# A change to a kernel

A Trainium2 kernel in Tile. Each change is traced through the code before it is run; then its result is given, and at the end why.

## The reference

~~~python
import math
import jax, jax.numpy as jnp
from jax import lax
import numpy as np
D_MODEL = 1024
BATCH = 1
SEQ = 1024
DEPTH = 2
D_MIX = D_MODEL
DN_HEADS = 4
DN_HEAD_DIM = 128
DN_WIDTH = DN_HEADS * DN_HEAD_DIM
DN_CONV = 4
CHUNK = 64
SC_WIDTH = D_MIX - DN_WIDTH
SC_GROUPS = 4
SC_GROUP_DIM = SC_WIDTH // SC_GROUPS
SC_CONV = 3
D_FF = ((8 * D_MODEL + 3 * 256 - 1) // (3 * 256)) * 256
W_IN_COLS = 4 * DN_WIDTH + 2 * DN_HEADS + 3 * SC_WIDTH
EPS = 1e-6
kernel_name = 'hybrid_gdn_shortconv_swiglu'
def rms_norm(x, gain):
    xf = x.astype(jnp.float32)
    y = xf * lax.rsqrt(jnp.mean(xf * xf, axis=-1, keepdims=True) + EPS)
    return (y * gain.astype(jnp.float32)).astype(x.dtype)
def l2_normalize(x):
    return x * lax.rsqrt(jnp.sum(x * x, axis=-1, keepdims=True) + EPS)
def causal_depthwise_conv(x, w):
    K = w.shape[0]
    T = x.shape[1]
    xp = jnp.pad(x, ((0, 0), (K - 1, 0), (0, 0)))
    y = xp[:, 0:T, :] * w[0]
    for j in range(1, K):
        y = y + xp[:, j:j + T, :] * w[j]
    return y
def chunk_gated_delta_rule(q, k, v, g, beta):
    Bsz, T, H, DK = q.shape
    DV = v.shape[-1]
    C = CHUNK
    N = T // C
    q = q * (DK ** -0.5)
    def to_chunks(t):
        return t.reshape(Bsz, N, C, H, t.shape[-1]).transpose(0, 3, 1, 2, 4)
    q, k, v = to_chunks(q), to_chunks(k), to_chunks(v)
    g = jnp.cumsum(g.reshape(Bsz, N, C, H).transpose(0, 3, 1, 2), axis=-1)
    beta = beta.reshape(Bsz, N, C, H).transpose(0, 3, 1, 2)
    causal = jnp.tril(jnp.ones((C, C), dtype=bool))
    strict = jnp.tril(jnp.ones((C, C), dtype=bool), -1)
    decay = jnp.exp(jnp.where(causal, g[..., :, None] - g[..., None, :], -jnp.inf))
    k_beta = k * beta[..., None]
    v_beta = v * beta[..., None]
    lower = jnp.where(strict, jnp.einsum('bhncd,bhnmd->bhncm', k_beta, k) * decay, 0.0)
    a_mat = lower + jnp.eye(C, dtype=jnp.float32)
    rhs = jnp.concatenate([v_beta, k_beta * jnp.exp(g)[..., None]], axis=-1)
    sol = lax.linalg.triangular_solve(a_mat, rhs, left_side=True, lower=True, unit_diagonal=True)
    u, w = sol[..., :DV], sol[..., DV:]
    qk = jnp.einsum('bhncd,bhnmd->bhncm', q, k) * decay
    q_dec = q * jnp.exp(g)[..., None]
    k_dec = k * jnp.exp(g[..., -1:] - g)[..., None]
    g_last = jnp.exp(g[..., -1])
    def step(S, xs):
        qk_i, q_dec_i, k_dec_i, u_i, w_i, gl_i = xs
        v_new = u_i - jnp.einsum('bhck,bhkv->bhcv', w_i, S)
        o_i = jnp.einsum('bhck,bhkv->bhcv', q_dec_i, S) + jnp.einsum('bhcm,bhmv->bhcv', qk_i, v_new)
        S = S * gl_i[..., None, None] + jnp.einsum('bhck,bhcv->bhkv', k_dec_i, v_new)
        return S, o_i
    xs = (jnp.moveaxis(qk, 2, 0), jnp.moveaxis(q_dec, 2, 0), jnp.moveaxis(k_dec, 2, 0),
          jnp.moveaxis(u, 2, 0), jnp.moveaxis(w, 2, 0), jnp.moveaxis(g_last, 2, 0))
    S0 = jnp.zeros((Bsz, H, DK, DV), dtype=jnp.float32)
    _, o = lax.scan(step, S0, xs)
    return o.transpose(1, 0, 3, 2, 4).reshape(Bsz, T, H, DV)
def hybrid_layer(x, norm1_g, w_in, dn_conv_w, dn_a_log, dn_dt_bias, dn_norm_g,
                 sc_conv_w, sc_norm_g, w_out, norm2_g, ffn_w_gate, ffn_w_up, ffn_w_down):
    Bsz, T, _ = x.shape
    h = rms_norm(x, norm1_g)
    proj = h @ w_in
    o1 = 3 * DN_WIDTH
    o2 = o1 + DN_WIDTH
    o3 = o2 + DN_HEADS
    o4 = o3 + DN_HEADS
    qkv, z, b_in, a_in, sc_in = proj[..., :o1], proj[..., o1:o2], proj[..., o2:o3], proj[..., o3:o4], proj[..., o4:]
    qkv = jax.nn.silu(causal_depthwise_conv(qkv, dn_conv_w)).astype(jnp.float32)
    q = l2_normalize(qkv[..., :DN_WIDTH].reshape(Bsz, T, DN_HEADS, DN_HEAD_DIM))
    k = l2_normalize(qkv[..., DN_WIDTH:2 * DN_WIDTH].reshape(Bsz, T, DN_HEADS, DN_HEAD_DIM))
    v = qkv[..., 2 * DN_WIDTH:].reshape(Bsz, T, DN_HEADS, DN_HEAD_DIM)
    beta = jax.nn.sigmoid(b_in.astype(jnp.float32))
    g = -jnp.exp(dn_a_log.astype(jnp.float32)) * jax.nn.softplus(
        a_in.astype(jnp.float32) + dn_dt_bias.astype(jnp.float32))
    o_dn = chunk_gated_delta_rule(q, k, v, g, beta)
    zf = z.astype(jnp.float32).reshape(Bsz, T, DN_HEADS, DN_HEAD_DIM)
    o_dn = (o_dn * lax.rsqrt(jnp.mean(o_dn * o_dn, axis=-1, keepdims=True) + EPS)
            * dn_norm_g.astype(jnp.float32) * jax.nn.silu(zf))
    o_dn = o_dn.reshape(Bsz, T, DN_WIDTH).astype(x.dtype)
    gate_b, gate_c, hv = sc_in[..., :SC_WIDTH], sc_in[..., SC_WIDTH:2 * SC_WIDTH], sc_in[..., 2 * SC_WIDTH:]
    y = gate_b * causal_depthwise_conv(gate_c * hv, sc_conv_w)
    yf = y.astype(jnp.float32).reshape(Bsz, T, SC_GROUPS, SC_GROUP_DIM)
    yf = yf * lax.rsqrt(jnp.mean(yf * yf, axis=-1, keepdims=True) + EPS)
    o_sc = (yf * sc_norm_g.astype(jnp.float32).reshape(SC_GROUPS, SC_GROUP_DIM)).reshape(Bsz, T, SC_WIDTH).astype(x.dtype)
    x = x + jnp.concatenate([o_dn, o_sc], axis=-1) @ w_out
    h2 = rms_norm(x, norm2_g)
    x = x + (jax.nn.silu(h2 @ ffn_w_gate) * (h2 @ ffn_w_up)) @ ffn_w_down
    return x
def setup_inputs(seed: int = 0) -> dict:
    key = jax.random.key(seed)
    ks = jax.random.split(key, 16)
    f32 = jnp.float32
    def nrm(k, shape, scale):
        return jax.random.normal(k, shape, f32) * scale
    def gain(k, shape):
        return 1.0 + 0.02 * jax.random.normal(k, shape, f32)
    x = nrm(ks[0], (BATCH, SEQ, D_MODEL), 1.0)
    norm1_g = gain(ks[1], (DEPTH, D_MODEL))
    w_in = nrm(ks[2], (DEPTH, D_MODEL, W_IN_COLS), D_MODEL ** -0.5)
    dn_conv_w = nrm(ks[3], (DEPTH, DN_CONV, 3 * DN_WIDTH), DN_CONV ** -0.5)
    dn_a_log = jnp.log(jax.random.uniform(ks[4], (DEPTH, DN_HEADS), f32, 1.0, 16.0))
    dt = jnp.exp(jax.random.uniform(ks[5], (DEPTH, DN_HEADS), f32, math.log(1e-3), math.log(1e-1)))
    dn_dt_bias = dt + jnp.log(-jnp.expm1(-dt))
    dn_norm_g = gain(ks[6], (DEPTH, DN_HEAD_DIM))
    sc_conv_w = nrm(ks[7], (DEPTH, SC_CONV, SC_WIDTH), SC_CONV ** -0.5)
    sc_norm_g = gain(ks[8], (DEPTH, SC_WIDTH))
    w_out = nrm(ks[9], (DEPTH, D_MIX, D_MODEL), D_MIX ** -0.5)
    norm2_g = gain(ks[10], (DEPTH, D_MODEL))
    ffn_w_gate = nrm(ks[11], (DEPTH, D_MODEL, D_FF), D_MODEL ** -0.5)
    ffn_w_up = nrm(ks[12], (DEPTH, D_MODEL, D_FF), D_MODEL ** -0.5)
    ffn_w_down = nrm(ks[13], (DEPTH, D_FF, D_MODEL), D_FF ** -0.5)
    final_norm_g = gain(ks[14], (D_MODEL,))
    return {'x': x, 'norm1_g': norm1_g, 'w_in': w_in, 'dn_conv_w': dn_conv_w,
            'dn_a_log': dn_a_log, 'dn_dt_bias': dn_dt_bias, 'dn_norm_g': dn_norm_g,
            'sc_conv_w': sc_conv_w, 'sc_norm_g': sc_norm_g, 'w_out': w_out,
            'norm2_g': norm2_g, 'ffn_w_gate': ffn_w_gate, 'ffn_w_up': ffn_w_up,
            'ffn_w_down': ffn_w_down, 'final_norm_g': final_norm_g}
def reference(x, norm1_g, w_in, dn_conv_w, dn_a_log, dn_dt_bias, dn_norm_g, sc_conv_w,
              sc_norm_g, w_out, norm2_g, ffn_w_gate, ffn_w_up, ffn_w_down, final_norm_g):
    for l in range(DEPTH):
        x = hybrid_layer(x, norm1_g[l], w_in[l], dn_conv_w[l], dn_a_log[l], dn_dt_bias[l],
                         dn_norm_g[l], sc_conv_w[l], sc_norm_g[l], w_out[l], norm2_g[l],
                         ffn_w_gate[l], ffn_w_up[l], ffn_w_down[l])
    return rms_norm(x, final_norm_g)
_drawn_inputs = setup_inputs
def setup_inputs(seed=0):
    import zlib
    import numpy as np
    out = dict(_drawn_inputs(seed))
    spreads = {}
    factors = {'dn_norm_g': 5.197, 'sc_norm_g': 3.296, 'norm2_g': 3.07, 'final_norm_g': 2.871}
    for name, (base, spread) in spreads.items():
        noise = np.random.default_rng([zlib.crc32(name.encode()), seed]).standard_normal(out[name].shape)
        drawn = base * np.exp(spread * noise) if base else spread * noise
        out[name] = __import__('jax').numpy.asarray(drawn.astype(out[name].dtype))
    for name, factor in factors.items():
        out[name] = (out[name] * factor).astype(out[name].dtype)
    return out
~~~

## The kernel

This version passes the check below. Parts that the changes do not touch are left out, as marked.

~~~python
from contextlib import ExitStack
import concourse.bass as bass
import concourse.tile as tile
from concourse import mybir
from concourse.masks import make_identity
from concourse._compat import with_exitstack
F32 = mybir.dt.float32
F32R = mybir.dt.float32r
I32 = mybir.dt.int32
AF = mybir.ActivationFunctionType
ALU = mybir.AluOpType
AX = mybir.AxisListType
PSUM = bass.MemoryType.PSUM
DRAM = bass.MemoryType.DRAM
P = 128
T = 1024
D = 1024
KD = D // P
HALF = 512
NH = 4
NC = T // P
DFF = 2816
# ... lines 23 to 34 stand in the diff
GJ = 3
NG = 3
def dram_ap(t, offset, dims):
    a = t[:]
    return bass.AP(a.tensor, a.offset + offset, dims)
@with_exitstack
def tile_hybrid(ctx, tc, x, norm1_g, w_in, dn_conv_w, dn_a_log, dn_dt_bias, dn_norm_g,
# ... lines 42 to 44 left out
    V, S, G, PE = nc.vector, nc.scalar, nc.gpsimd, nc.tensor
    dma = nc.sync.dma_start
    DEPTH = norm1_g.shape[0]
    const = ctx.enter_context(tc.tile_pool(name="const", bufs=1))
    ring = ctx.enter_context(tc.tile_pool(name="ring", bufs=4))
    hpool = ctx.enter_context(tc.tile_pool(name="hpool", bufs=NHB))
    wp = ctx.enter_context(tc.tile_pool(name="wp", bufs=1))
# ... lines 52 to 58 stand in the diff
        if tag == "h":
            return hpool.tile([P, HALF], dt, tag=tag, name=name)
        if tag == "pre":
            t = prep_.tile([P, 16 + HALF], dt, tag=tag, name=name)
            return t[0:shape[0], 0:shape[-1]] if len(shape) == 2 else t[:, 0:HALF].rearrange("p (c i) -> p c i", i=shape[-1])
        return wp.tile(list(shape), dt, tag=tag, bufs=SB[tag], name=name)
    def ps_(tag, name, shape=(P, HALF)):
        return pp.tile(list(shape), F32, tag=tag, bufs=PS[tag], name=name)
    dram = ctx.enter_context(tc.tile_pool(name="dram", bufs=1, space=DRAM))
    ident = const.tile([P, P], F32, name="ident")
# ... lines 69 to 73 left out
    G.affine_select(out=tri, in_=tri, compare_op=ALU.is_ge, fill=0.0, base=0,
                    pattern=[[1, P]], channel_multiplier=-1)
# ... lines 76 to 81 left out
    def c_norm1(l, k):
        return cst1[:, l * 8 + k:l * 8 + k + 1]
# ... lines 84 to 95 left out
    xd = dram.tile([P, KD, T], F32, name="xd")
# ... lines 97 to 126 left out
    def split_w(view, name, kd=KD, w=P, eng=None, tags=None):
        raw = ring.tile([P, kd, w], F32, tag="raw", bufs=3, name=f"raw_{name}")
        dma(raw, view)
        return split_raw(raw, name, eng, tags)
    def split_raw(raw, name, eng=None, tags=None):
        if tags:
            hi, lo = [sb(t, f"{p}_{name}", list(raw.shape), F32R) for t, p in zip(tags, ("hi", "lo"))]
        else:
            hi = ring.tile(list(raw.shape), F32R, tag="whi", bufs=3, name=f"hi_{name}")
            lo = ring.tile(list(raw.shape), F32R, tag="wlo", bufs=3, name=f"lo_{name}")
# ... lines 137 to 147 stand in the diff
        m = sm.tile([P, 4], F32, tag="rr", bufs=2, name=f"rr_{name}")
        V.tensor_scalar(m, ssq, 1.0 / D, EPS, ALU.mult, ALU.add)
        y = sm.tile([P, 4], F32, tag="rowr", bufs=4, name=f"rowr_{name}")
        V.tensor_copy(y, rsqrt(m, [P, 4], name, stream))
        return y
    def make_h(xs, r, gain, bc, name):
        for c in range(4):
            PE.matmul(bc[:, c * P:(c + 1) * P], lhsT=r[:, c:c + 1].broadcast_to([P, P]), rhs=ident,
                      start=True, stop=True)
        res = []
        for k in range(KD):
            hi, lo = hpair(name, k)
            t = sb("z", f"ht_{name}_{k}")
            V.scalar_tensor_tensor(t, xs(k), gain(k), bc, ALU.mult, ALU.mult)
            S.copy(hi, t)
            (G if k % 2 else V).tensor_tensor(lo, t, hi.bitcast(F32), ALU.subtract)
            res.append((hi, lo))
# ... lines 165 to 171 stand in the diff
        key = (l, name)
        if key not in pre_w:
            pre_w[key] = split_w(w_in[l][:, c0:c0 + w].rearrange("(k p) c -> p k c", p=P), name, w=w)
        return pre_w.pop(key)
    def w_in_early(l):
# ... lines 177 to 183 stand in the diff
        def split():
            both = sm.tile([P, KD, 16], F32R, tag="w_ba", bufs=1, name=f"w_ba{l}")
            S.copy(both[:, :, 0:8], raw)
            G.tensor_tensor(both[:, :, 8:16], raw, both[:, :, 0:8].bitcast(F32), ALU.subtract)
            pre_w[l, "ba"] = both
            for t, name, eng in raws:
                pre_w[l, name] = split_raw(t, name, eng)
        return split
    st1 = sb("rr0", "st1", (n_st1, P))
# ... lines 193 to 199 stand in the diff
    dma(st1[0:DEPTH * 8, :], norm1_g.rearrange("l (k p) -> (l k) p", p=P))
    dma(st1[DEPTH * 8:DEPTH * 16, :], norm2_g.rearrange("l (k p) -> (l k) p", p=P))
    dma(st1[DEPTH * 16:, :], dn_conv_w.rearrange("l j (c p) -> (l j c) p", p=P))
    dma(st2[0:DEPTH, :], dn_norm_g)
    dma(st2[DEPTH:DEPTH * 13, :], sc_conv_w.rearrange("l j (c p) -> (l j c) p", p=P))
# ... lines 205 to 208 left out
    xp = [[None, None] for _ in range(4)]
    for c in range(4):
        for kk in range(2):
            xp[c][kk] = sb(("k", "q")[kk], f"xp_{c}_{kk}")
            dma(xp[c][kk], x[0, HALF + c * P:HALF + (c + 1) * P, kk * HALF:(kk + 1) * HALF])
# ... lines 214 to 227 stand in the diff
    for st, cst, n in ((st1, cst1, n_st1), (st2, cst2, n_st2)):
        ps = ps_("aux", "cps")
        PE.transpose(ps[:, :n], st, ident[:n, :n])
        V.tensor_copy(cst, ps[:, :n])
    split_early()
# ... lines 233 to 254 stand in the diff
    for t in yd + wd:
        dma(full_ap(t), zero)
    for l in range(DEPTH):
        if True:
            w_l = w_in[l]
            hs = [h0, h1]
            sh4 = [P, 4, P]
            def aux(name, shape=(P, HALF)):
                return ps_("aux", name, shape)
            def fx(name, shape=(P, HALF)):
                return ps_("fx", name, shape)
            def bank(tag):
                return lambda name, shape: ps_(tag, name, shape)
            def wcols(c0, n=P):
                return w_l[:, c0:c0 + n].rearrange("(k p) c -> p k c", p=P)
            beta = sm.tile([P, NC, NH], F32, tag="beta", name=f"beta{l}", bufs=1)
            gcum = sm.tile([P, NC, NH], F32, tag="gcum", name=f"gcum{l}", bufs=1)
            neta = sm.tile([P, NC, NH], F32, tag="neta", name=f"neta{l}", bufs=1)
            ngl = sm.tile([P, NC, NH], F32, tag="ngl", name=f"ngl{l}", bufs=1)
            def ba():
# ... lines 275 to 291 left out
                def st(tag):
                    return sm.tile(sh, F32, tag=f"ba_{tag}", bufs=1, name=f"{tag}{nm}")
# ... lines 294 to 298 left out
                y, w, s, s2, p_ = st("y"), st("w"), st("s"), st("e"), st("p")
# ... lines 300 to 316 left out
                gtp = fx(f"gtp{nm}", (32, HALF))
                PE.transpose(gtp[:, :P], gcum.rearrange("p c h -> p (c h)"), ident)
                grow = sm.tile([32, P], F32, tag="grow", bufs=1, name=f"grow{nm}")
                V.tensor_copy(grow, gtp[:, :P])
                dma(gd[:], grow)
# ... lines 322 to 330 stand in the diff
                if key not in halos:
                    halos[key] = sm.tile([P, 3], F32, tag=f"halo{key}", bufs=1, name=f"halo{key}_{l}")
                return halos[key]
            def conv_silu(ps, chan, key, half, dst, name):
                halo = halo_of(key)
# ... lines 336 to 350 left out
            units = {}
            kvq_w = {}
            def kvq(hd, half, ty):
                c0, ch = {"k": (512, 4), "q": (0, 0), "v": (1024, 8)}[ty]
                if (hd, ty) not in kvq_w:
# ... lines 356 to 362 stand in the diff
                sq = sb("sqp", f"sq{nm}", sh4)
                for c in range(4):
                    S.activation(sq[:, c, :], ps[:, c, :], AF.Square, accum_out=dst[:, c:c + 1])
            def transposed(src, nm, bank):
                t = bank(nm, sh4)
                for c in range(4):
                    PE.transpose(t[:, c, :], src[:, c * P:(c + 1) * P], ident)
# ... lines 370 to 398 stand in the diff
                row = sb("row", f"row_{nm}", sh4)
# ... lines 400 to 432 stand in the diff
                ub = sb("ub", f"ub_{l}_{g}", (np_, B, B))
                yb = sb("yb", f"yb_{l}_{g}", (np_, B, B))
                tb = sb("tb", f"tb_{l}_{g}", (np_, B * B // 4))
                for i in range(4):
                    dma(ub[i * 4 * NB:(i + 1) * 4 * NB], diag_ap(ud[i]))
# ... lines 438 to 451 left out
            def merge(hd, half, slot):
                nm = f"{l}_{hd}_{half}"
                U = units[hd, half]["U"]
                Y = sb("Y", f"Y_{nm}", sh4)
                X = sb("X", f"X_{nm}", (P, 4, 64))
                dma(X[0:64], dram_ap(wd[slot], 0, [[128, 64], [USZ, 4], [1, 64]]))
                dma(X[64:96, :, 0:32], dram_ap(wd[slot], 64 * 129, [[128, 32], [USZ, 4], [1, 32]]))
                dma(Y, full_ap(yd[slot]))
                rp = aux(f"rp32_{nm}", (P, 4, 32))
                for c in range(4):
                    for o in (0, 64):
                        i0, i1 = slice(o, o + 32), slice(o + 32, o + 64)
                        PE.matmul(rp[i1, c, :], lhsT=U[i0, c, i1], rhs=X[i0, c, 0:32], start=True, stop=True)
# ... lines 465 to 470 stand in the diff
                        i0, i1 = slice(o, o + 32), slice(o + 32, o + 64)
                        PE.matmul(yp[i0, 0, c, :], lhsT=R[i1, c, :], rhs=Y[i1, c, i1], start=True, stop=True)
                    PE.matmul(yp[32:64, 1, c, :], lhsT=Y[32:64, c, 32:64], rhs=R[32:64, c, :],
                              start=True, stop=True)
# ... lines 475 to 485 stand in the diff
                V.tensor_copy(Y[0:64, :, 64:], yp[0:64])
                units[hd, half]["Y"] = Y
            state = {}
# ... lines 489 to 527 stand in the diff
                    sumsq(op[hd], mo[:, i * 4:i * 4 + 4], f"o_{nm}_{i}")
                    V.tensor_tensor(mo[:, i * 4:i * 4 + 4], mo[:, i * 4:i * 4 + 4], units[hd, half]["s2"][:, h4], ALU.mult)
                V.tensor_scalar(mo, mo, 1.0 / P, EPS, ALU.mult, ALU.add)
                ro = rsqrt(mo, [P, 8], f"ro{nm}", "o")
                for i, hd in enumerate(hds):
                    V.scalar_tensor_tensor(mo[:, i * 4:i * 4 + 4], units[hd, half]["s"][:, h4], 0.5, ro[:, i * 4:i * 4 + 4],
                                           ALU.mult, ALU.mult)
                    on = sb("v2", f"on_{nm}_{i}", sh4)
# ... lines 536 to 541 stand in the diff
                th = sb("pre", f"th_{nm}")
                S.activation(th, ps, AF.Tanh, scale=0.5)
# ... lines 544 to 553 stand in the diff
            def sconv(g):
                w = [split_w(wcols(c0 + g * P), f"{t}sc{l}_{g}") for t, c0 in (("c", 2568), ("h", 3080), ("b", 2056))]
                for half in range(2):
                    nm = f"sc{l}_{g}_{half}"
                    pre = sb("pre", f"pre_{nm}", (P, 3 + HALF))
                    halo = halo_of(f"s{g}")
                    if half == 0:
                        G.memset(pre[:, 0:2], 0.0)
                    else:
                        V.tensor_copy(pre[:, 0:2], halo[:, 0:2])
                    m = pre[:, 2:2 + HALF]
                    S.copy(m, proj(w[0], half, f"c{nm}"))
                    V.tensor_tensor(m, proj(w[1], half, f"h{nm}"), m, ALU.mult)
                    if half == 0:
                        V.tensor_copy(halo[:, 0:2], pre[:, HALF:HALF + 2])
                    y = sb("y", f"y_{nm}")
                    S.activation(y, m, AF.Copy, scale=c_sconv(l, 2, g))
                    for j in range(2):
# ... lines 572 to 578 stand in the diff
                V.tensor_scalar(m, m, 1.0 / P, EPS, ALU.mult, ALU.add)
                r = rsqrt(m, [P, 32], f"r_{nm}", "s")
                rp = fx(f"rt_{nm}", (32, HALF))
                PE.transpose(rp[:, :P], r, ident)
# ... lines 583 to 632 stand in the diff
                if d == 0:
                    S.activation(acc[0], src, AF.Square)
                    return
                sq = sb("z", f"sq_{name}")
                S.activation(sq, src, AF.Square)
# ... lines 638 to 649 left out
            def split(src, tags, name, eng=V):
                res = []
                for tag, p in zip(tags, ("hi", "lo")):
                    nm = f"{p}_{name}"
                    res.append(hpool.tile([P, HALF], F32R, tag="h", name=nm) if tag == "h"
# ... lines 655 to 658 left out
            B = {q: [] for q in QORD}
            cnt = [0, 0, 0]
            class Weights:
# ... lines 662 to 666 left out
                def load(self, i):
                    self.m.append(ring.tile([P, 2 * self.nj, P], F32, tag="raw", bufs=3, name=f"m{i}_{self.name}"))
                    dma(self.m[i], self.view(i))
                def split(self, src, n, qs):
                    hi = ring.tile([P, n * self.nj, P], F32R, tag="whi", bufs=3, name=f"hi{qs[0]}_{self.name}")
                    lo = ring.tile([P, n * self.nj, P], F32R, tag="wlo", bufs=3, name=f"lo{qs[0]}_{self.name}")
# ... lines 673 to 680 left out
                def parts(self):
                    self.load(1)
                    m = self.m
                    s = sb(("yb", "ub")[cnt[0] % 2], f"s_{self.name}", (P, 2 * self.nj, P))
# ... lines 685 to 687 left out
                    s1, s2 = [s.rearrange("p (j s) c -> p s j c", s=2)[:, i] for i in range(2)]
# ... lines 689 to 730 left out
                            V.tensor_tensor(self.u2, ps["P7"], self.u2, ALU.add)
# ... lines 732 to 748 left out
            for half in range(2):
                nm = f"{l}_{half}"
                for i, k in enumerate(korder):
                    oh, ol = hpair(f"o{nm}", i)
                    ot = sb("q", f"ot_{nm}_{k}")
                    dma(ot, od[k][half][:])
                    if k >= 4:
                        rb = sb("kdec", f"rb_{nm}_{k}")
# ... lines 757 to 835 left out
                    G.tensor_tensor(st["P7"], b22, b12, ALU.subtract)
                    G.tensor_tensor(st["P4"], b21, st["P6"], ALU.subtract)
# ... lines 838 to 872 left out
            xT = [[None] * KD, [None] * KD]
# ... lines 874 to 916 left out
            def end(half, acc):
                nonlocal h0, h1
                r = stats(acc[half], f"n1_{l + 1}_{half}")
                if not last_layer:
# ... lines 921 to 928 left out
                    else:
                        h1 = h
                    return
                for c in range(4):
                    ts_ = slice(half * HALF + c * P, half * HALF + (c + 1) * P)
                    tl = slice(c * P, (c + 1) * P)
                    xt = ring.tile([P, D], F32, tag="raw", bufs=3, name=f"xo_{half}_{c}")
# ... lines 936 to 970 left out
def kernel(**inputs):
# ... lines 972 to 977 left out
    arrays, args = {}, []
    for name in _INS:
        a = _np.ascontiguousarray(inputs[name])
        arrays[f"in_{name}_dram"] = a
        args.append(nc.dram_tensor(f"in_{name}_dram", a.shape, _mybir.dt.from_np(a.dtype), kind="ExternalInput").ap())
# ... lines 983 to 990 left out
~~~

## The check

Each version is built for the chip and then run in the instruction-level simulator with its race detector on. The run must end, and the outputs must be finite and agree with the reference within bounds. A version can fail by a data race, a semaphore race, a deadlock, NaN or inf, wrong values, a read of memory that it has not written, or a refusal by the build. The simulator fills memory that was never written with NaN and refuses most reads of bytes that still belong to an earlier tile. Tile gives a tile its slot at its first write; tiles of one tag take their slots in the order in which the code first writes them, while other ready work may be reordered; a deadlock over slots is found when the kernel is built. The race detector takes semaphore waits and drains, with what follows from them, as order. Queue order serves between TensorE's matmuls and transposes, except in the row-tile case below; on another engine it does not order a compute instruction's write after an earlier compute instruction's read, whatever the distance. It also counts as data races, when nothing orders them, two engines on one PSUM bank and 32-partition quadrant, reads included; two matmuls from different row tiles of one tiling mode into one bank and quadrant; and two Pool instructions in which different Q7 cores both read or both write the same 16 partitions, the cores being counted from each operand's start partition. A wait on an engine's compute instruction covers its earlier compute instructions. Most reads of SBUF or PSUM bytes last written under another tensor's name are refused, padding included.

## Change 1, to the kernel above

~~~diff
--- before.py
+++ after.py
@@ -23,12 +23,13 @@
 NF = DFF // P
 EPS = 1e-6
 BASE = 32
+LAG, TOK_LAG, SC_LAG, INV_LAG, GATE_LAG = 6, 36, 30, 110, 10
 NHB = 32
 QORD = ("P1", "P6", "P5", "P2", "P7", "P3", "P4")
 ADDS = {"P1": (0,), "P6": (), "P5": (1, 3), "P2": (0,), "P7": (2, 3), "P3": (1,), "P4": (2,)}
 BANKS = ("ch0", "ch1", "o0", "o1", "mm", "mm", "aux", "fx")
 BT = {"P1": [("h", "h")] * 4, "P2": [("h", "h")] * 4, "P6": [("h", "h")] * 4, "P5": [("h", "h")] * 4,
-      "P7": [("k", "q")] * 4, "P3": [("kdec", "v2")] * 4, "P4": [("U", "Y"), ("U", "Y"), ("row", "A"), ("v", "A")]}
+      "P7": [("k", "q")] * 4, "P3": [("kdec", "v2")] * 4, "P4": [("U", "Y"), ("U", "Y"), ("row", "A"), ("row", "A")]}
 BT2 = {"P1": [("h", "h")] * 3, "P5": [("h", "h")] * 3, "P2": [("h", "h")] * 3, "P6": [("h", "h")] * 3,
        "P7": [("k", "q")] * 3, "P3": [("kdec", "v2")] * 3, "P4": [("k", "q"), ("kdec", "v2"), ("h", "h")]}
 STG = ("pre", "h", "pre", "h", "pre", "h")
@@ -52,7 +53,7 @@
     prep_ = ctx.enter_context(tc.tile_pool(name="prep", bufs=3))
     sm = ctx.enter_context(tc.tile_pool(name="sm", bufs=2))
     pp = ctx.enter_context(tc.tile_pool(name="pp", bufs=1, space=PSUM))
-    SB = {"y": 2, "z": 4, "k": 4, "v": 1, "q": 4, "row": 1, "eta": 1, "sqp": 1, "kdec": 4, "v2": 4, "U": 4, "A": 4,
+    SB = {"y": 2, "z": 4, "k": 4, "q": 4, "row": 2, "eta": 1, "sqp": 1, "kdec": 4, "v2": 4, "U": 4, "A": 4,
           "Y": 4, "ub": 1, "yb": 1, "tb": 1, "X": 1, "R": 2, "rr0": 1, "rr1": 1, "vn0": 1, "vn1": 1, "St": 6}
     PS = {"mm": 2, "fx": 1, "aux": 1, "ch0": 1, "ch1": 1, "o0": 1, "o1": 1}
     def sb(tag, name, shape=(P, HALF), dt=F32):
@@ -137,11 +138,13 @@
         S.copy(hi, raw)
         (eng or V).tensor_tensor(lo, raw, hi.bitcast(F32), ALU.subtract)
         return hi, lo
-    def mm3(ps, w, m, n):
+    last_mm = [None]
+    def mm3(ps, w, m, n, tick=None):
         for k in range(n):
-            PE.matmul(ps, lhsT=w(k)[0], rhs=m(k)[0], start=k == 0, stop=False)
-            PE.matmul(ps, lhsT=w(k)[0], rhs=m(k)[1], start=False, stop=False)
-            PE.matmul(ps, lhsT=w(k)[1], rhs=m(k)[0], start=False, stop=k == n - 1)
+            for i, j in ((0, 0), (0, 1), (1, 0)):
+                last_mm[0] = PE.matmul(ps, lhsT=w(k)[i], rhs=m(k)[j], start=k + i + j == 0, stop=k + i == n).ins
+                if tick:
+                    tick()
     def hpair(name, k):
         return [hpool.tile([P, HALF], F32R, tag="h", name=f"h{p}_{name}_{k}") for p in ("hi", "lo")]
     def row_r(ssq, name, stream="n"):
@@ -165,7 +168,7 @@
         return res
     def wsl(w):
         return lambda k: (w[0][:, k, :], w[1][:, k, :])
-    XT0 = ["U"] * 4 + ["row", "eta", "v", "sqp"]
+    XT0 = ["U"] * 4 + ["row", "eta", "row", "sqp"]
     XT1 = ["Y"] * 4 + ["A"] * 4
     pre_w = {}
     def w_in_tile(l, c0, name, w=P):
@@ -177,7 +180,7 @@
         raw = sm.tile([P, KD, 8], F32, tag="ba_raw", bufs=1, name=f"raw_ba{l}")
         dma(raw, w_in[l][:, 2048:2056].rearrange("(k p) c -> p k c", p=P))
         raws = []
-        for c0, name, eng in ((512, f"k{l}_0", G), (0, f"q{l}_0", G)):
+        for c0, name, eng in ((512, f"k{l}_0", G), (0, f"q{l}_0", G), (1024, f"v{l}_0", G)):
             t = ring.tile([P, KD, P], F32, tag="raw", bufs=3, name=f"raw_{name}")
             dma(t, w_in[l][:, c0:c0 + P].rearrange("(k p) c -> p k c", p=P))
             raws.append((t, name, eng))
@@ -193,7 +196,8 @@
     st2 = sb("rr1", "st2", (n_st2, P))
     xts = []
     for c in range(4):
-        xt = ring.tile([P, D], F32, tag="raw", bufs=3, name=f"xt_{c}") if c < 3 else sb("ub", f"xt_{c}", (P, D))
+        xt = sb(("ub", "yb")[c], f"xt_{c}", (P, D)) if c < 2 else \
+            ring.tile([P, D], F32, tag=("whi", "wlo")[c - 2], bufs=3, name=f"xt_{c}")
         dma(xt, x[0, c * P:(c + 1) * P, :])
         xts.append(xt)
     split_early = w_in_early(0)
@@ -214,14 +218,17 @@
     XTB = ("ch0", "ch1", "o0", "o1")
     xT = [[sb(XT0[k], f"xT0_{k}") for k in range(KD)], [sb(XT1[k], f"xT1_{k}") for k in range(KD)]]
     ss = sm.tile([P, 4], F32, tag="ss0", name="ss0")
+    s2x = sm.tile([P, 4, 2], F32, tag="ss1", bufs=1, name="ss1_0")
     for c, xt in enumerate(xts):
-        sq = sb("yb", f"sq0_{c}", (P, D))
-        S.activation(sq, xt, AF.Square, accum_out=ss[:, c:c + 1])
+        for kk in range(2):
+            sq = sb("v2", f"sq0_{c}_{kk}")
+            S.activation(sq, xt[:, kk * HALF:(kk + 1) * HALF], AF.Square, accum_out=s2x[:, c, kk:kk + 1])
         for kk in range(2):
             ps = ps_(XTB[(c * 2 + kk) % 4], f"xtp_{c}_{kk}", (P, 4, P))
             for k in range(4):
                 PE.transpose(ps[:, k, :], xt[:, (kk * 4 + k) * P:(kk * 4 + k + 1) * P], ident)
             if c == 3 and kk == 0:
+                V.tensor_tensor(ss, s2x[:, :, 0], s2x[:, :, 1], ALU.add)
                 r = row_r(ss, "n1_0_0")
             for k in range(4):
                 V.tensor_copy(xT[0][kk * 4 + k][:, c * P:(c + 1) * P], ps[:, k, :])
@@ -233,22 +240,25 @@
     h0 = make_h(lambda k: xT[0][k], r, lambda k: c_norm1(0, k), ps_("fx", "bc_n1_0_0"), "n1_0_0")
     for k in range(KD):
         dma(xd[:, k, 0:HALF], xT[0][k])
-    s2x = sm.tile([P, 4, 2], F32, tag="ss1", bufs=1, name="ss1_1")
-    for c in range(4):
-        for kk in range(2):
-            sq = sb("z", f"sq1_{c}_{kk}")
-            S.activation(sq, xp[c][kk], AF.Square, accum_out=s2x[:, c, kk:kk + 1])
-            ps = ps_(XTB[(c * 2 + kk) % 4], f"xtp1_{c}_{kk}", (P, 4, P))
-            for k in range(4):
-                PE.transpose(ps[:, k, :], xp[c][kk][:, k * P:(k + 1) * P], ident)
-            for k in range(4):
-                S.copy(xT[1][kk * 4 + k][:, c * P:(c + 1) * P], ps[:, k, :])
-    ss = sm.tile([P, 4], F32, tag="ss0", name="ss0_1")
-    V.tensor_tensor(ss, s2x[:, :, 0], s2x[:, :, 1], ALU.add)
-    r = row_r(ss, "n1_0_1")
-    h1 = make_h(lambda k: xT[1][k], r, lambda k: c_norm1(0, k), ps_("fx", "bc_n1_0_1"), "n1_0_1")
-    for k in range(KD):
-        dma(xd[:, k, HALF:], xT[1][k])
+    def x_half1():
+        s2x = sm.tile([P, 4, 2], F32, tag="ss1", bufs=1, name="ss1_1")
+        for c in range(4):
+            for kk in range(2):
+                sq = sb("v2", f"sq1_{c}_{kk}")
+                S.activation(sq, xp[c][kk], AF.Square, accum_out=s2x[:, c, kk:kk + 1])
+                ps = ps_(XTB[(c * 2 + kk) % 4], f"xtp1_{c}_{kk}", (P, 4, P))
+                for k in range(4):
+                    PE.transpose(ps[:, k, :], xp[c][kk][:, k * P:(k + 1) * P], ident)
+                for k in range(4):
+                    S.copy(xT[1][kk * 4 + k][:, c * P:(c + 1) * P], ps[:, k, :])
+        ss = sm.tile([P, 4], F32, tag="ss0", name="ss0_1")
+        V.tensor_tensor(ss, s2x[:, :, 0], s2x[:, :, 1], ALU.add)
+        r = row_r(ss, "n1_0_1")
+        h = make_h(lambda k: xT[1][k], r, lambda k: c_norm1(0, k), ps_("fx", "bc_n1_0_1"), "n1_0_1")
+        for k in range(KD):
+            dma(xd[:, k, HALF:], xT[1][k])
+        return h
+    h1 = None
     S.activation(alog, alog, AF.Exp)
     zero = sb("kdec", "zero", (P, 4, P))
     G.memset(zero, 0.0)
@@ -322,9 +332,26 @@
                 V.tensor_scalar(ngl, gcum, -1.0, None, ALU.mult)
                 S.activation(neta, gcum, AF.Exp)
                 V.tensor_scalar(neta, neta, -1.0, None, ALU.mult)
+            jobs = []
+            def spawn(gen, lag=0):
+                jobs.append([lag, gen])
+            def move(job):
+                with tc.issue_after(last_mm[0]):
+                    try:
+                        job[0] = next(job[1])
+                    except StopIteration:
+                        jobs.remove(job)
+            def tick():
+                for job in list(jobs):
+                    job[0] -= 1
+                    if job[0] <= 0:
+                        move(job)
+            def drain():
+                while jobs:
+                    move(min(jobs, key=lambda j: j[0]))
             def proj(w, half, name):
                 ps = ps_("mm", f"ps_{name}")
-                mm3(ps, wsl(w), lambda k: hs[half][k], KD)
+                mm3(ps, wsl(w), lambda k: hs[half][k], KD, tick)
                 return ps
             halos = {}
             def halo_of(key):
@@ -356,7 +383,7 @@
                     kvq_w[hd, ty] = w_in_tile(l, c0 + hd * P, f"{ty}{l}_{hd}")
                 nm = f"{ty}{l}_{hd}_{half}"
                 ps = proj(kvq_w[hd, ty], half, nm)
-                dst = sb(ty, f"{ty}T_{nm}")
+                dst = sb({"v": "z"}.get(ty, ty), f"{ty}T_{nm}")
                 conv_silu(ps, ch + hd, f"c{ty}{hd}", half, dst, nm)
                 units.setdefault((hd, half), {})[ty] = dst
             def sumsq(ps, dst, nm):
@@ -370,29 +397,38 @@
                 return t
             def s8(tag, nm, bufs=2, n=8):
                 return sm.tile([P, n], F32, tag=f"d_{tag}", bufs=bufs, name=f"{tag}_{nm}")
+            def key_tok(hd, half):
+                nm = f"{l}_{hd}_{half}"
+                u, ss = units[hd, half], stat(hd)["ss"]
+                ktok = transposed(u["k"], f"ktok_{nm}", aux)
+                u["kdec"] = sb("kdec", f"kdec_{nm}", sh4)
+                S.copy(u["kdec"], ktok)
+                sumsq(ktok, ss[:, half * 4:half * 4 + 4], f"k_{nm}")
+            def query_tok(hd, half):
+                nm = f"{l}_{hd}_{half}"
+                qtok = transposed(units[hd, half]["q"], f"qtok_{nm}", fx)
+                sumsq(qtok, stat(hd)["ss"][:, 8 + half * 4:12 + half * 4], f"q_{nm}")
+            stats_of = {}
+            def stat(hd):
+                if hd not in stats_of:
+                    nm = f"{l}_{hd}"
+                    stats_of[hd] = {"ss": s8("ss", nm, 2, 16), "gl": s8("gl", nm, 3)}
+                return stats_of[hd]
             def head_stats(hd):
-                nm = f"{l}_{hd}"
-                ss = s8("ss", nm, 2, 16)
-                for half in range(2):
-                    u = units[hd, half]
-                    ktok = transposed(u["k"], f"ktok_{nm}_{half}", aux)
-                    u["kdec"] = sb("kdec", f"kdec_{nm}_{half}", sh4)
-                    S.copy(u["kdec"], ktok)
-                    sumsq(ktok, ss[:, half * 4:half * 4 + 4], f"k_{nm}_{half}")
-                    qtok = transposed(u["q"], f"qtok_{nm}_{half}", bank("ch0"))
-                    sumsq(qtok, ss[:, 8 + half * 4:12 + half * 4], f"q_{nm}_{half}")
+                nm, d = f"{l}_{hd}", stat(hd)
+                ss = d["ss"]
                 V.tensor_scalar(ss, ss, 4 * EPS, None, ALU.add)
                 r = rsqrt(ss, [P, 16], f"r_{nm}", "kq")
                 irk, c2, s_, s2_ = s8("irk", nm), s8("c2", nm), s8("s", nm, 3), s8("s2", nm, 3)
-                V.tensor_tensor(irk, ss[:, 0:8], r[:, 0:8], ALU.mult)
                 V.tensor_tensor(c2, beta[:, :, hd], r[:, 0:8], ALU.mult)
                 V.tensor_tensor(c2, c2, r[:, 0:8], ALU.mult)
+                V.tensor_tensor(irk, ss[:, 0:8], r[:, 0:8], ALU.mult)
                 V.tensor_scalar(s_, r[:, 8:16], 128.0 ** -0.5, None, ALU.mult)
                 V.tensor_tensor(s2_, s_, s_, ALU.mult)
-                gl = s8("gl", nm, 3)
+                d.update(irk=irk, c2=c2, s=s_, s2=s2_)
                 for half in range(2):
-                    units[hd, half].update(irk=irk, c2=c2, s=s_, s2=s2_, gl=gl)
-            def prep(hd, half, slot):
+                    units[hd, half].update(d)
+            def decay(hd, half):
                 nm = f"{l}_{hd}_{half}"
                 u = units[hd, half]
                 h4 = slice(half * 4, half * 4 + 4)
@@ -400,33 +436,43 @@
                 dma(row, dram_ap(gd, (half * 16 + hd) * P, [[0, P], [NH * P, 4], [1, P]]))
                 eta = sb("eta", f"eta_{nm}", sh4)
                 S.activation(eta, row, AF.Exp)
-                V.tensor_copy(u["gl"][:, h4], eta[:, :, P - 1])
-                kd = s8("kd", nm, 2, 4)
+                V.tensor_copy(stat(hd)["gl"][:, h4], eta[:, :, P - 1])
+                kd = s8("kd", nm, 4, 4)
                 V.tensor_tensor(kd, row[:, :, P - 1], gcum[:, h4, hd], ALU.subtract)
                 S.activation(kd, kd, AF.Exp)
-                c2 = u["c2"][:, h4]
-                V.tensor_tensor(kd, kd, c2, ALU.mult)
                 G.affine_select(out=row, in_=row, compare_op=ALU.is_ge, fill=-1e30, base=0,
                                 pattern=[[0, 4], [1, P]], channel_multiplier=-1)
                 for c in range(4):
                     S.activation(row[:, c, :], row[:, c, :], AF.Exp, bias=ngl[:, half * 4 + c, hd:hd + 1])
-                G.tensor_tensor(row, row, c2.unsqueeze(2).broadcast_to(sh4), ALU.mult)
-                V.tensor_tensor(u["kdec"], u["kdec"], kd.unsqueeze(2).broadcast_to(sh4), ALU.mult)
-                vtok = transposed(u["v"], f"vtok_{nm}", bank("ch1"))
-                v2 = sb("v2", f"v2_{nm}", sh4)
-                V.scalar_tensor_tensor(v2, vtok, 0.5, u["irk"][:, h4].unsqueeze(2).broadcast_to(sh4),
-                                       ALU.mult, ALU.mult)
+                u.update(row=row, eta=eta, kd=kd)
+            def gram(hd, half, slot):
+                nm = f"{l}_{hd}_{half}"
+                u = units[hd, half]
+                h4 = slice(half * 4, half * 4 + 4)
+                row, c2 = u["row"], u["c2"][:, h4]
+                V.tensor_tensor(row, row, c2.unsqueeze(2).broadcast_to(sh4), ALU.mult)
                 U = sb("U", f"U_{nm}", sh4)
                 A = sb("A", f"A_{nm}", sh4)
                 for src, dst in (("k", U), ("q", A)):
-                    gp = ps_({"k": "o0", "q": "o1"}[src], f"g{src}_{nm}", sh4)
+                    gp = ps_({"k": "aux", "q": "fx"}[src], f"g{src}_{nm}", sh4)
                     for c in range(4):
                         cs = slice(c * P, (c + 1) * P)
                         PE.matmul(gp[:, c, :], lhsT=u["k"][:, cs], rhs=u[src][:, cs], start=True, stop=True)
                     V.tensor_tensor(dst, gp, row, ALU.mult)
-                G.tensor_tensor(u["q"], u["q"], eta.rearrange("p c i -> p (c i)"), ALU.mult)
                 dma(full_ap(ud[slot]), U)
-                u.update(U=U, A=A, v2=v2)
+                G.tensor_tensor(u["q"], u["q"], u["eta"].rearrange("p c i -> p (c i)"), ALU.mult)
+                V.tensor_tensor(u["kd"], u["kd"], c2, ALU.mult)
+                V.tensor_tensor(u["kdec"], u["kdec"], u["kd"].unsqueeze(2).broadcast_to(sh4), ALU.mult)
+                u.update(U=U, A=A)
+            def value_tok(hd, half):
+                nm = f"{l}_{hd}_{half}"
+                u = units[hd, half]
+                h4 = slice(half * 4, half * 4 + 4)
+                vtok = transposed(u["v"], f"vtok_{nm}", aux)
+                v2 = sb("v2", f"v2_{nm}", sh4)
+                V.scalar_tensor_tensor(v2, vtok, 0.5, u["irk"][:, h4].unsqueeze(2).broadcast_to(sh4),
+                                       ALU.mult, ALU.mult)
+                u["v2"] = v2
             def invert(g):
                 B = BASE
                 np_ = 4 * 4 * NB
@@ -465,6 +511,7 @@
                 R = sb("R", f"R32_{nm}", (P, 4, 32))
                 for o in (32, 96):
                     S.activation(R[o:o + 32], rp[o:o + 32], AF.Copy, scale=-1.0)
+                yield LAG
                 yp = aux(f"yp32_{nm}", (P, 2, 4, 32))
                 for c in range(4):
                     for o in (0, 64):
@@ -475,11 +522,13 @@
                 V.tensor_copy(X[32:64, :, 0:32], yp[32:64, 1, :, :])
                 for o in (0, 64):
                     V.tensor_copy(Y[o:o + 32, :, o + 32:o + 64], yp[o:o + 32, 0, :, :])
+                yield LAG
                 rp = aux(f"rp64_{nm}", (P, 4, 64))
                 for c in range(4):
                     PE.matmul(rp[64:, c, :], lhsT=U[0:64, c, 64:], rhs=X[0:64, c, :], start=True, stop=True)
                 R = sb("R", f"R64_{nm}", (P, 4, 64))
                 S.activation(R[64:], rp[64:], AF.Copy, scale=-1.0)
+                yield LAG
                 yp = aux(f"yp64_{nm}", (P, 4, 64))
                 for c in range(4):
                     PE.matmul(yp[0:64, c, :], lhsT=R[64:, c, :], rhs=Y[64:, c, 64:], start=True, stop=True)
@@ -489,39 +538,47 @@
             def chain(g, half):
                 hds = (2 * g, 2 * g + 1)
                 op = {hd: ps_(f"o{hd % 2}", f"op_{l}_{hd}_{half}", sh4) for hd in hds}
+                def chp(hd, n, c):
+                    return ps_(f"ch{hd % 2}", f"{n}_{l}_{hd}_{half}_{c}", (P, P))
                 for c in range(4):
                     first = half == 0 and c == 0
                     last = half == 1 and c == 3
                     cs = slice(c * P, (c + 1) * P)
+                    rr, vn = {}, {}
                     for hd in hds:
-                        u, nm, St = units[hd, half], f"{l}_{hd}_{half}_{c}", state.get(hd)
-                        def chp(n):
-                            return ps_(f"ch{hd % 2}", f"{n}_{nm}", (P, P))
+                        u = units[hd, half]
                         if first:
-                            rr = u["v2"][:, c, :]
-                        else:
-                            cp = chp("kS")
-                            PE.matmul(cp, lhsT=u["k"][:, cs], rhs=St, start=True, stop=True)
-                            rr = sb(f"rr{hd % 2}", f"rr_{nm}", (P, P))
-                            V.scalar_tensor_tensor(rr, cp, neta[:, half * 4 + c, hd:hd + 1], u["v2"][:, c, :],
-                                                   ALU.mult, ALU.add)
-                        cp = chp("TR")
-                        PE.matmul(cp, lhsT=u["Y"][:, c, :], rhs=rr, start=True, stop=True)
-                        vn = sb(f"vn{hd % 2}", f"vn_{nm}", (P, P))
-                        S.copy(vn, cp)
+                            rr[hd] = u["v2"][:, c, :]
+                            continue
+                        cp = chp(hd, "kS", c)
+                        PE.matmul(cp, lhsT=u["k"][:, cs], rhs=state[hd], start=True, stop=True)
+                        rr[hd] = sb(f"rr{hd % 2}", f"rr_{l}_{hd}_{half}_{c}", (P, P))
+                        V.scalar_tensor_tensor(rr[hd], cp, neta[:, half * 4 + c, hd:hd + 1], u["v2"][:, c, :],
+                                               ALU.mult, ALU.add)
+                        PE.matmul(op[hd][:, c, :], lhsT=u["q"][:, cs], rhs=state[hd], start=True, stop=False)
+                    if not first:
+                        yield LAG
+                    for hd in hds:
+                        cp = chp(hd, "TR", c)
+                        PE.matmul(cp, lhsT=units[hd, half]["Y"][:, c, :], rhs=rr[hd], start=True, stop=True)
+                        vn[hd] = sb(f"vn{hd % 2}", f"vn_{l}_{hd}_{half}_{c}", (P, P))
+                        S.copy(vn[hd], cp)
+                    yield LAG
+                    for hd in hds:
+                        u = units[hd, half]
                         if not last:
-                            cp = chp("SU")
-                            PE.matmul(cp, lhsT=u["kdec"][:, c, :], rhs=vn, start=True, stop=True)
-                            Sn = sb("St", f"S_{nm}", (P, P))
+                            cp = chp(hd, "SU", c)
+                            PE.matmul(cp, lhsT=u["kdec"][:, c, :], rhs=vn[hd], start=True, stop=True)
+                            Sn = sb("St", f"S_{l}_{hd}_{half}_{c}", (P, P))
                             if first:
                                 V.tensor_copy(Sn, cp)
                             else:
-                                V.scalar_tensor_tensor(Sn, St, u["gl"][:, half * 4 + c:half * 4 + c + 1], cp,
+                                V.scalar_tensor_tensor(Sn, state[hd], u["gl"][:, half * 4 + c:half * 4 + c + 1], cp,
                                                        ALU.mult, ALU.add)
                             state[hd] = Sn
-                        if not first:
-                            PE.matmul(op[hd][:, c, :], lhsT=u["q"][:, cs], rhs=St, start=True, stop=False)
-                        PE.matmul(op[hd][:, c, :], lhsT=u["A"][:, c, :], rhs=vn, start=first, stop=True)
+                        PE.matmul(op[hd][:, c, :], lhsT=u["A"][:, c, :], rhs=vn[hd], start=first, stop=True)
+                    if not last:
+                        yield LAG
                 nm, h4 = f"{l}_{g}_{half}", slice(half * 4, half * 4 + 4)
                 mo = s8("mo", nm)
                 for i, hd in enumerate(hds):
@@ -536,6 +593,9 @@
                     for c in range(4):
                         S.activation(on[:, c, :], op[hd][:, c, :], AF.Copy, scale=mo[:, i * 4 + c:i * 4 + c + 1])
                     units[hd, half]["on"] = on
+                yield GATE_LAG
+                for hd in hds:
+                    gate(hd, half)
             def zproj(hd, half, w):
                 nm = f"z{l}_{hd}_{half}"
                 ps = proj(w, half, nm)
@@ -544,10 +604,14 @@
                 z = sb("z", f"z_{nm}")
                 V.scalar_tensor_tensor(z, th, 1.0, ps, ALU.add, ALU.mult)
                 units[hd, half]["z"] = z
+                gate(hd, half)
             def gate(hd, half):
                 u = units[hd, half]
+                if "on" not in u or "z" not in u or "gated" in u:
+                    return
+                u["gated"] = True
                 z = u["z"]
-                ot = transposed(u["on"].rearrange("p c i -> p (c i)"), f"ot_{l}_{hd}_{half}", bank(f"ch{hd % 2}"))
+                ot = transposed(u["on"].rearrange("p c i -> p (c i)"), f"ot_{l}_{hd}_{half}", aux)
                 V.tensor_tensor(z, ot.rearrange("p c i -> p (c i)"), z, ALU.mult)
                 dma(od[hd][half][:], z)
             sc_m = sm.tile([P, 4, NC], F32, tag="s_m", bufs=1, name=f"m_sc{l}")
@@ -572,7 +636,10 @@
                         V.scalar_tensor_tensor(y, pre[:, j:j + HALF], c_sconv(l, j, g), y, ALU.mult, ALU.add)
                     V.tensor_tensor(y, proj(w[2], half, f"b{nm}"), y, ALU.mult)
                     dma(od[4 + g][half][:], y)
-                    sumsq(transposed(y, f"sp_{nm}", fx), sc_m[:, g, half * 4:half * 4 + 4], f"_{nm}")
+                    def stats_job(y=y, half=half, nm=nm):
+                        sumsq(transposed(y, f"sp_{nm}", fx), sc_m[:, g, half * 4:half * 4 + 4], f"_{nm}")
+                        yield from ()
+                    spawn(stats_job(), SC_LAG)
             def sc_norm():
                 nm = f"sc{l}"
                 m = sc_m.rearrange("p g c -> p (g c)")
@@ -583,50 +650,61 @@
                 rrow = sm.tile([32, P], F32, tag="grow", bufs=1, name=f"rrow_{nm}")
                 V.tensor_copy(rrow, rp[:, :P])
                 dma(rd[:], rrow)
-            for g in range(2):
-                slots = {}
-                for hd in (2 * g, 2 * g + 1):
-                    if hd == 0:
-                        for ty in "kqv":
-                            kvq(hd, 0, ty)
+            def call(fn, *args):
+                fn(*args)
+                yield from ()
+            def head(hd, group):
+                order = [(ty, half) for half in range(2) for ty in "kqv"] if hd == 0 else \
+                    [(ty, half) for ty in "kqv" for half in range(2)]
+                for ty, half in order:
+                    if hd == 0 and (ty, half) == ("k", 1):
+                        if l == 0:
+                            hs[1] = x_half1()
                         ba()
-                        for ty in "kq":
-                            kvq(hd, 1, ty)
-                    else:
-                        for ty in "kq":
-                            for half in range(2):
-                                kvq(hd, half, ty)
+                    if ty == "v":
+                        decay(hd, half)
+                    kvq(hd, half, ty)
+                    if ty == "k":
+                        spawn(call(key_tok, hd, half), TOK_LAG)
+                    elif ty == "q":
+                        spawn(call(query_tok, hd, half), TOK_LAG)
+                def finish():
                     head_stats(hd)
+                    yield 12
                     for half in range(2):
-                        if (hd, half) != (0, 0):
-                            kvq(hd, half, "v")
-                        slots[hd, half] = len(slots)
-                        prep(hd, half, slots[hd, half])
+                        gram(hd, half, (hd % 2) * 2 + half)
+                        value_tok(hd, half)
+                        yield 24
+                    if group is not None:
+                        spawn(group, 0)
+                spawn(finish(), TOK_LAG)
+            def group(g):
+                yield 12
                 invert(g)
+                yield INV_LAG
                 for half in range(2):
                     for hd in (2 * g, 2 * g + 1):
-                        merge(hd, half, slots[hd, half])
+                        yield from merge(hd, half, (hd % 2) * 2 + half)
+                    yield LAG
+                    yield from chain(g, half)
+            head(0, None)
+            head(1, group(0))
+            for hd in range(2):
+                w = split_w(wcols(1536 + hd * P), f"z{l}_{hd}")
                 for half in range(2):
-                    chain(g, half)
-                if g == 0:
-                    for hd in range(2):
-                        w = split_w(wcols(1536 + hd * P), f"z{l}_{hd}")
-                        for half in range(2):
-                            zproj(hd, half, w)
-                    for half in range(2):
-                        for hd in range(2):
-                            gate(hd, half)
-                    sconv(0)
+                    zproj(hd, half, w)
+            sconv(0)
+            head(2, None)
+            head(3, group(1))
             for g in range(1, 4):
                 sconv(g)
-            sc_norm()
             w = [split_w(wcols(1536 + hd * P), f"z{l}_{hd}") for hd in (2, 3)]
             for half in range(2):
                 for i in range(2):
                     zproj(2 + i, half, w[i])
-            for half in range(2):
-                for i in range(2):
-                    gate(2 + i, half)
+                    if half + i == 0:
+                        sc_norm()
+            drain()
         if True:
             last_layer = l + 1 == DEPTH
             def accum_sq(acc, src, d, name):
~~~

### Trace

1. Hunks, in order.
- Constants: five lags are added; BT "P4" moves ("v","A") to ("row","A").
- SB: tag "v" goes away and "row" rises from 1 to 2.
- `mm3` gains `tick` and records `last_mm[0]`.
- XT0: "v" becomes "row".
- `w_in_early` also loads `v{l}_0`.
- x tiles of half 0 move to ub, yb, whi, wlo; their squares go to "v2" in two pieces through `s2x`.
- The half 1 transposes become `x_half1()`, called later.
- A job queue is added: `spawn`, `move`, `tick`, `drain`.
- v tiles go to tag "z".
- `head_stats`/`prep` split into `key_tok`, `query_tok`, `head_stats`, `decay`, `gram`, `value_tok`; these use banks aux and fx.
- `merge` and `chain` become generators; `gate` runs when both inputs exist.
- `sconv` spawns its statistics with `SC_LAG`.
- The driver becomes `head`, `finish`, `group`; `sc_norm()` moves into the last z loop, followed by `drain()`.

2. `mm3` flags. `start=k + i + j == 0` is true only for k=0, (0,0). `stop=k + i == n` needs i=1 and k=n-1, the third product of the last k; k=n never occurs. With n=8 there are 24 matmuls, and so 24 ticks, per `proj`. The flags equal the old ones, which closes the point.

3. Startup tiles. `xt_2`, `xt_3` take one slot each of whi and wlo (bufs 3); three raw slots now serve k, q, v weights. `[P, D]` fp32 is 4096 bytes, the same as a `[P, 8, 128]` slot. `ss` is summed from `s2x` at c=3 before `row_r`, and at that point all eight squares are in code ahead of it. XT0 needs two "row" slots and has two. Closed.

4. Space. "v" loses one 2 KiB slot and "row" gains one, so SB is level; the z slots now also take v. The kd tag grows by 2 tiles of 4 fp32, which is small.

5. Does deferring `x_half1` block? The xp tiles fill all four "k" and all four "q" slots, and `kvq(0,0,"k")` wants a k slot before `x_half1` in code. The work of `x_half1` on `xp[0][0]` needs a v2 slot, bank ch0, the ss1 slot and all four Y slots, none of which waits for kT. Other ready work may be reordered, so the xp tiles drain. `hs[1]` is set before the first half 1 projection. Closed.

6. eta has one slot, and `decay(0,1)` comes in code before `gram(0,0)` reads eta(0,0). Does gram(0,0) need eta(0,1)? It needs row(0,0), c2, k, q, eta(0,0), kd and kdec. c2 comes from `ss`, written by the tok jobs, and from beta. None of these needs eta(0,1), so eta(0,1) simply waits. No cycle is visible.

7. Tick clock for a layer, 24 per projection, zero at the first k.
- head 0 ends at 144; its finish runs head_stats at 180, gram(0,0) at 192, gram(0,1) at 216. The last token job, query_tok(0,1), ran at 120+36=156, before 180.
- head 1 ends at 288; head_stats 324, gram 336 and 360, group(0) spawned at 384, invert at 397.
- INV_LAG puts merge(0,0) at 507, chain(0,0) at 549, its last kS at 597, gates at 625; merge half 1 runs 625 to 661, chain 667 to 733, gates 743.
- head 2 runs 528 to 672, with gram(2,0) at 720. U(0,0) was released by 525 and A(0,0) by 609, so gk in aux does not wait on an unissued merge.

8. Could k(2,0), emitted at about 552, deadlock? All four k slots are held until chain(0,0) emits its c=3 kS at 597. That matmul has an edge to the q(2,0) projection current at 597, and q(2,0) needs an "mm" bank that k(2,0) or k(2,1) gives back. It is given back without the dst if `conv_silu` first copies `ps` to "pre". Those lines (336 to 350) are left out, so this is neither confirmed nor charged. The other tags met here: kdec(0,0) is freed at 609 with an edge into q(2,1), z slots at 625 before v(2,0) at 648. These have emission ahead of need or no return edge.

9. Chain order. In each c, the q matmul with `start=True` into `op[hd][:, c, :]` now comes before TR, and the A matmul has `start=first`. For c≥1 in a half, the kS and SU matmuls lie in ch banks, not in o banks, so between the start and the stop of column block c no other group opens in that o bank for the head. `state[hd]` is replaced only in the third part, after all of its readers. Closed.

10. The sconv statistics. Each half ends with `spawn(stats_job(), SC_LAG)`, and SC_LAG is 30. Apart from the in-place `V.tensor_scalar` of `sc_norm`, the job alone writes `sc_m[:, g, half * 4:half * 4 + 4]`, through the `accum_out` of `sumsq`. Who guarantees that all 32 columns are written before `sc_norm` reads `m = sc_m.rearrange("p g c -> p (g c)")`?
- sconv(3) runs ticks 1104 to 1248. Half 0 ends at 1176, so its job fires at 1206. Half 1 ends at 1248, so its job is due at 1278.
- Next, `w = [split_w(...) ...]` makes no matmul and no tick.
- `zproj(2, 0, w[0])` calls one `proj`: 24 ticks, to 1272. The job counter is 30-24=6, above zero, so `if job[0] <= 0` does not move it.
- `if half + i == 0: sc_norm()` is then true at once. `drain()` stands only after the whole loop.

11. Can anything else move that job early? `move` is called from `tick` and `drain` only, and `jobs` decrements each entry once per tick. Other generators running in the same ticks issue bare `PE.matmul` without `tick`. So in code, `sc_norm` precedes the last statistics job by six ticks, and that is a trace-time fact, the same under every schedule.

12. Effect. `sc_m` is `[P, 4, NC]` with tag "s_m" and bufs=1; between its tile() call and `def sconv` no memset stands. In layer 0, `V.tensor_scalar(m, m, 1.0 / P, EPS, ...)` reads all 32 columns while columns 28 to 31 (g=3, half 1) have had no writer. Tile derives dependencies from traced accesses, so it makes the later squares wait for this read rather than the reverse. Those four columns, 16 bytes per partition, were never written and hold NaN. The job at 1278 afterwards deposits a raw sum that nobody uses.

13. Other uses of lag against a direct call: `head_stats` is itself a job at 36 after the last v, while the last token job is due 36 after q, 24 ticks sooner. `drain()` flushes group(1) before the output stage. These hold.

14. Weighing: step 8 is only a possibility resting on lines left out. Step 10 is certain in code order on every schedule: `sc_norm` reads four unwritten columns of `sc_m`. The forecast is a failure by a read of memory never written.

Verdict before the run: it reads memory that it has not written, or goes out of bounds (chance of passing: 4 in 100).

### Result

The version produced NaN or inf.

~~~text
NonfiniteError: gd_109 has 65536 nan elements, 100%
~~~

## Trying a fix

No step of the trace found this one. The message names `gd_109`: 65536 elements, 100% NaN. `decay` reads `gd` through `[[0, P], [NH * P, 4], [1, P]]`, which is 128 × 4 × 128 = 65536 elements, so one whole read is NaN. In `head`, the new order for `hd == 0` is k, q, v of half 0, then half 1. `decay(0, 0)` runs at ("v", 0), but `ba()`, which holds `dma(gd[:], grow)`, `gcum` and `ngl`, runs only at ("k", 1). Layer 1 would read the stale `gd`. The `if ty == "v":` placement is the fault. A repair must put that `decay` after `ba()`; moving `ba()` forward would also drag `x_half1()` forward. Steps 10 to 12 hold a second slip of this kind: `sc_norm()` precedes the last statistics job.

~~~diff
--- before.py
+++ after.py
@@ -662,5 +662,6 @@
                             hs[1] = x_half1()
                         ba()
-                    if ty == "v":
+                        decay(0, 0)
+                    if ty == "v" and (hd, half) != (0, 0):
                         decay(hd, half)
                     kvq(hd, half, ty)
@@ -703,5 +704,5 @@
                 for i in range(2):
                     zproj(2 + i, half, w[i])
-                    if half + i == 0:
+                    if (half, i) == (0, 1):
                         sc_norm()
             drain()
~~~

`decay(0, 0)` now follows `ba()` at tick 72, far ahead of `gram(0, 0)` at 192, and every `decay` still occurs once, in the same order for row, eta and kd slots. `sc_norm()` runs once, after 48 ticks, past the 30 of `SC_LAG`. No tile is added. The remaining risk is a slot cycle from the new positions, or a race or wrong value later in the kernel that the first NaN hid; the left-out lines keep that open. Chance of passing: 77 in 100.

The patched version passed the check.

The pass confirms the order of `ba()` and `decay(0, 0)`; the patched version was not run on a chip. The patch cures the fault and gives up only the early placing of that `decay`. The `sc_norm()` hunk was not tested alone; it moves that call behind one more projection, and a call after `drain()` would also stand behind the last statistics job. That moving `ba()` forward would drag `x_half1()` along rests on left-out lines 275 to 291.

## Why change 1 failed

Dependencies are taken from the accesses in the order in which the code makes them, so a read placed before its writer gets no wait on it. The driver fixes the order of calls, so this holds on every schedule. A chip would be harmed: it would take whatever the buffer held as decay values. Before the change `prep` for head 0 was called after `ba()`, which protected these reads.

The trace in hindsight. The forecast was wrong about the place: it named a never-written read in `sc_norm`, while the run stopped at a read in `decay`, placed far earlier in the code.

Step 6 looked at `decay` but asked only about eta's slot; no step asked whether `ba()` comes first. Step 14 rests on that omission.

Step 13, "24 ticks sooner", holds only for head 0; for heads 1 to 3 it is 48 (276 against 324 for head 1). Its `drain()` sentence is also false: `group(1)`, spawned at 912, reaches its last gates at 1271 by ticks alone, so the `drain()` at 1344 finds no job left. Step 9, "In each c, the q matmul", is false for c=0 of half 0, where `continue` skips it.

The fault of steps 10 to 12 stands in the printed code (1272 against 1278; not run alone). The patched version lacks it: there `sc_norm()` follows the second `zproj`, at 1296. Step 8 rested on left-out lines; the patched version, with the same slots, was built, and that settles the doubt about a deadlock.

To carry over. When a monolithic routine is split into pieces called from a reordered driver, list for each piece the tiles and DRAM buffers it reads and walk the driver's first trip to see that each writer is called before it. Do the same for a direct call that consumes what delayed jobs write.
